# A change to a kernel

A Trainium2 kernel in Tile for eight cores. Each change is traced through the code before it is run; then its result is given, and at the end why.

## The inputs

From the reference program:

~~~python
D_MODEL = 1024
BATCH = 1
SEQ = 512
DEPTH = 2
CONV_WIDTH = 512
CONV_KSIZE = 3
ATTN_HEADS = 8
HEAD_DIM = 64
ATTN_WIDTH = ATTN_HEADS * HEAD_DIM
IDX_HEADS = 8
IDX_DIM = 64
INDEX_TOPK = 256
Q_BLOCK = 128
ROPE_THETA = 10000.0
POOL_WINDOWS = (2, 4, 8, 16)
POOL_GROUPS = 4
POOL_WIDTH = 512
POOL_GROUP_DIM = POOL_WIDTH // POOL_GROUPS
N_BRANCHES = 3
RMS_EPS = 1e-6
IN_SPLITS = (CONV_WIDTH, CONV_WIDTH, CONV_WIDTH, CONV_WIDTH,
             ATTN_WIDTH, ATTN_WIDTH, ATTN_WIDTH, ATTN_WIDTH,
             IDX_HEADS * IDX_DIM, IDX_DIM, IDX_HEADS,
             POOL_WIDTH, POOL_WIDTH,
             N_BRANCHES * D_MODEL)
IN_WIDTH = 4 * CONV_WIDTH + 4 * ATTN_WIDTH + IDX_HEADS * IDX_DIM + IDX_DIM + IDX_HEADS + 2 * POOL_WIDTH + N_BRANCHES * D_MODEL
kernel_name = "hybrid_gated_conv_dsa_pool_trunk"
_drawn_inputs = setup_float32
def setup_float32(seed: int = 0) -> dict:
    key = jax.random.key(0)
    ks = jax.random.split(key, 13)
    f32 = jnp.float32
    L = DEPTH
    return {
        "x": jax.random.normal(ks[0], (BATCH, SEQ, D_MODEL), f32),
        "norm_g": 1.0 + 0.1 * jax.random.normal(ks[1], (L, D_MODEL), f32),
        "w_in": jax.random.normal(ks[2], (L, D_MODEL, IN_WIDTH), f32) * D_MODEL ** -0.5,
        "conv_w": jax.random.normal(ks[3], (L, CONV_KSIZE, CONV_WIDTH), f32) * CONV_KSIZE ** -0.5,
        "w_out_conv": jax.random.normal(ks[4], (L, CONV_WIDTH, D_MODEL), f32) * CONV_WIDTH ** -0.5,
        "q_norm_g": 1.0 + 0.1 * jax.random.normal(ks[5], (L, HEAD_DIM), f32),
        "k_norm_g": 1.0 + 0.1 * jax.random.normal(ks[6], (L, HEAD_DIM), f32),
        "w_out_attn": jax.random.normal(ks[7], (L, ATTN_WIDTH, D_MODEL), f32) * ATTN_WIDTH ** -0.5,
        "pool_w": jax.random.normal(ks[8], (L, POOL_GROUPS, POOL_GROUP_DIM, POOL_GROUP_DIM), f32) * POOL_GROUP_DIM ** -0.5,
        "pool_scale": 1.0 + 0.1 * jax.random.normal(ks[9], (L, POOL_WIDTH), f32),
        "w_out_pool": jax.random.normal(ks[10], (L, POOL_WIDTH, D_MODEL), f32) * POOL_WIDTH ** -0.5,
        "w_o": jax.random.normal(ks[11], (L, D_MODEL, D_MODEL), f32) * D_MODEL ** -0.5,
    }
def setup_float32(seed=0):
    import zlib
    import numpy as np
    out = dict(_drawn_inputs(seed))
    spreads = {}
    factors = {'q_norm_g': 6.33, 'k_norm_g': 7.092}
    for name, (base, spread) in spreads.items():
        noise = np.random.default_rng([zlib.crc32(name.encode()), seed]).standard_normal(out[name].shape)
        drawn = base * np.exp(spread * noise) if base else spread * noise
        out[name] = __import__('jax').numpy.asarray(drawn.astype(out[name].dtype))
    for name, factor in factors.items():
        out[name] = (out[name] * factor).astype(out[name].dtype)
    return out
def setup_inputs():
    return {k: jnp.asarray(v).astype(jnp.bfloat16) for k, v in setup_float32(0).items()}
~~~

## The kernel

This version passes the check below. Parts that the changes do not touch are left out, as marked.

~~~python
from contextlib import nullcontext
import math
import numpy as np
import ml_dtypes
from concourse import mybir
import concourse.bass as bass
from concourse.libnrt import CoreAddress, logical_to_physical_core_id, get_dma_mask_from_physical as mask
A = mybir.AluOpType
F = mybir.ActivationFunctionType
X = mybir.AxisListType
bf = mybir.dt.bfloat16
f16 = mybir.dt.float16
f32 = mybir.dt.float32
f8 = mybir.dt.float16
G = [list(range(8))]
NEG = -1e30
def input_shard_spec():
    return {"x": (None, ("core_a", "core_b", "hbm"), None)}
def _tables():
    inv = 1.0 / (10000.0 ** (np.arange(0, 64, 2, dtype=np.float32) / np.float32(64)))
    ang = np.arange(512, dtype=np.float32)[:, None] * inv[None, :].astype(np.float32)
    c, s = np.cos(ang).T, np.sin(ang).T
    C = np.concatenate([c, c, c, c], 0).astype(np.float32)
    S = np.concatenate([-s, s, -s, s], 0).astype(np.float32)
# ... lines 25 to 45 left out
def kernel(tc, ins, outs):
# ... lines 47 to 55 left out
    with tc.sbuf_pool(name="cst", bufs=1) as K, tc.sbuf_pool(name="wts", bufs=1) as W, \
            tc.sbuf_pool(name="act", bufs=1) as P, tc.sbuf_pool(name="tmp", bufs=1) as T, \
            tc.psum_pool(name="psc", bufs=4) as QS, tc.psum_pool(name="ppj", bufs=4) as QP:
        def ld(shape, src, dt, name, pool=K):
            t = pool.tile(shape, dt, name=name)
            nc.sync.dma_start(out=t[:], in_=src)
            return t
        def exchange(dst, src, stream, behind=None, **pat):
            slots = 20 if not opened else 1
            opened.append(stream)
            with (tc.issue_after(behind.ins) if behind is not None else nullcontext()), tc.collective(replica_groups=G, shared_outs=[dst], sems=slots, stream=f"{stream}{len(opened)}") as cc:
                r = cc.sems[-1]
                inc = cc.remote_dma_broadcast_einops(dst, src, remote_sem=r, **pat)
                trig.append(cc.triggers[-1])
                return cc.wait_inc(r, inc, acquire=[dst])
        mhalf = K.tile([128, 8], f32, name="mhalf")
        nc.vector.memset(mhalf[:], -0.5)
        warmed = T.tile([128, 1], f32, name="warmed")
        nc.scalar.activation(out=warmed[:], in_=mhalf[:, 0:1], func=F.Square)
        hh = P.tile([128, 8, 64], f16, name="hh")
        nc.vector.memset(hh[:], 0.0)
        ones = K.tile([128, 1], f32, name="ones")
        nc.vector.memset(ones[:], 1.0)
        idb = K.tile([128, 128], bf, name="idb")
        nc.scalar.dma_start(out=idb[:], in_=dident[:, :])
        x_own = ld([64, 1024], ins["x"][0], bf, "x_own")
        stg0 = K.tile([16, 128], bf, name="stg0")
        nc.scalar.dma_start(out=stg0[:], in_=ins["norm_g"][:, :].rearrange("l (k p) -> (l k) p", p=128))
        pid_act = nc.scalar.partition_id()
        tb = K.tile([128, 384], f32, name="tb")
        nc.scalar.dma_start(out=tb[:], in_=dcore[bass.ds(pid_act, 1)].rearrange("a p f -> (a p) f"))
        Co, So, cmask = tb[:, 0:64], tb[:, 64:128], tb[:, 128:384]
        idt = K.tile([128, 128], f32, name="idt")
        nc.gpsimd.tensor_copy(idt[:], idb[:])
        permt = K.tile([128, 128], f32, name="permt")
        hv2 = lambda z: z.rearrange("p (g h d) -> p g h d", g=2, h=2)
        nc.gpsimd.tensor_copy(hv2(permt[:]), hv2(idt[:])[:, :, ::-1, :])
        selt = K.tile([128, 2, 64], f16, name="selt")
        stg = K.tile([32, 128], bf, name="stg")
        nc.vector.memset(stg[:], 0.0)
        gnb = K.tile([128, 2, 2, 64], bf, name="gnb")
        chain = []
        opened = []
        trig = []
        gate = [None]
        deep = [3]
        def stream(dst, src):
            depth = deep[0]
            d = nc.sync.dma_start(out=dst, in_=src)
            if len(chain) >= depth:
                after(d, chain[-depth])
            if gate[0] is not None:
                after(d, gate[0])
                gate[0] = None
            chain.append(d)
        def after(d, e):
            tc.add_manual_dep(d.ins, e.ins.name, mybir.DependencyInfo(mybir.DependencyClass.Sync, mybir.DependencyReason.DATA), reason="pace")
# ... lines 113 to 115 left out
        def load(l, *names):
            w, wi = wl[l], w_in[l]
            def piece(t, lo, start, n, k0=0, k1=8):
                src = wi[:, k0:k1, start:start + n] if isinstance(start, int) else wi[:, k0:k1, bass.ds(start, n)]
                stream(t[:, k0:k1, lo:lo + n], src)
            for nm in names:
                if nm == "idx":
                    w["ikw"] = W.tile([128, 8, 72], bf, name=f"wikw{l}")
                    w["idx"] = W.tile([128, 8, 512], bf, name=f"widx{l}", tag="widxA" if l == 0 else "widxB")
                    w["ikr"] = W.tile([128, 8, 2, 64], bf, name=f"wikr{l}", tag="wikr")
                    piece(w["ikw"], 0, 4608, 72)
                    for k in range(0, 8, 2):
                        piece(w["idx"], 0, 4096, 512, k, k + 2)
                elif nm in ("kq", "cA", "cB", "ag"):
                    w[nm] = W.tile([128, 8, 128], bf, name=f"w{nm}{l}")
                    for i, c in enumerate({"kq": (2560, 2048), "cA": (512, 0), "cB": (1024, 1536), "ag": (3584, 5192)}[nm]):
                        piece(w[nm], 64 * i, pid * 64 + c, 64)
                elif nm == "uv":
                    w["uv"] = W.tile([128, 8, 192], bf, name=f"wuv{l}")
                    piece(w["uv"], 0, grp * 128 + 4680, 128)
                elif nm == "v":
                    piece(w["uv"], 128, pid * 64 + 3072, 64)
                elif nm == "mg":
                    w["mg"] = W.tile([128, 8, 384], bf, name=f"wmg{l}")
                    for k in (0, 4):
                        piece(w["mg"], 0, pid * 384 + 5704, 384, k, k + 4)
                elif nm == "pw":
                    w["pw"] = W.tile([128, 64], bf, name=f"wpw{l}")
                    stream(w["pw"][:], ins["pool_w"][l, bass.ds(grp, 1), :, bass.ds(half * 64, 64)].rearrange("g c d -> (g c) d"))
                else:
                    key = {"oc": "w_out_conv", "op": "w_out_pool", "oa": "w_out_attn"}.get(nm, "w_o")
                    lo, hi = {"wo": (0, l), "wo2": (l, 7), "wo3": (7, 8)}.get(nm, (0, 4))
                    if key == "w_o":
                        src = ins[key][l].rearrange("(k p) n -> p k n", p=128)
                    else:
                        src = ins[key][l].rearrange("(p k) n -> p k n", k=4)
                    if lo == 0:
                        w[nm] = W.tile([128, 8 if nm == "wo" else 4, 1024], bf, name=f"w{nm}")
                    for k in range(lo, hi):
                        stream(w[nm[:2]][:, k], src[:, k])
        def rotate(l):
            eng = nc.gpsimd
            src, dst = wl[l]["ikw"][:, :, 0:64], wl[l]["ikr"]
            eng.tensor_copy(dst[:, :, 0, :], src)
            eng.tensor_copy(dst[:, :, 1, :].rearrange("p k (h d) -> p k h d", h=2), src.rearrange("p k (h d) -> p k h d", h=2)[:, :, ::-1, :])
# ... lines 161 to 163 left out
        ropet = K.tile([128, 2, 4, 64], f32, name="ropet")
        bandt = K.tile([128, 272], f16, name="bandt")
        def small_tables():
            stream(ropet[:], drope[:, :, :, :])
            for i, key in enumerate(("k_norm_g", "q_norm_g")):
                nc.sync.dma_start(out=gnb[:, :, i, :], in_=ins[key][:, :].unsqueeze(0).to_broadcast([128, 2, 64]))
            nc.sync.dma_start(out=stg[18:24, 0:64], in_=ins["conv_w"][:, :, bass.ds(pid * 64, 64)].rearrange("l j c -> (l j) c"))
            nc.sync.dma_start(out=stg[24:26, 64:128], in_=ins["pool_scale"][:, bass.ds(pid * 64, 64)])
            nc.sync.dma_start(out=bandt[:], in_=dband[bass.ds(pid, 1)].rearrange("a p f -> (a p) f"))
        jt = QS.tile([128, 512], f32, name="sc")
        def keep(n, pt):
            for _ in range(n):
                nc.tensor.matmul(pt[:], hh[:, 0:2, :].rearrange("p a b -> p (a b)"), hh[:].rearrange("p a b -> p (a b)"), start=True, stop=True)
        fl = lambda z: z.rearrange("p a b -> p (a b)")
        keep(6, jt)
        gt = K.tile([128, 32], f32, name="gt")
        xT = K.tile([128, 8, 64], f32, name="xT0")
        rotate(0)
        id16 = K.tile([128, 128], f16, name="id16")
        id2 = K.tile([128, 128], f32, name="id2")
        idh = K.tile([128, 128], f16, name="idh")
        def idents():
            nc.gpsimd.tensor_scalar(out=id16[:], in0=idt[:], scalar1=0.5, scalar2=None, op0=A.mult)
            nc.gpsimd.tensor_scalar(out=id2[:], in0=idt[:], scalar1=2.0, scalar2=None, op0=A.mult)
            for a in range(2):
                nc.gpsimd.tensor_scalar(out=selt[:, a, :], in0=idt[:, 64 * a:64 * a + 64], scalar1=1024.0, scalar2=None, op0=A.mult)
            nc.gpsimd.tensor_copy(idh[:], idt[:])
        def tables0():
            pg2 = QP.tile([128, 32], bf, name="pj")
            nc.tensor.transpose(pg2[:], stg[:], idb[0:32, 0:32])
            nc.scalar.activation(out=gt[:, 16:32], in_=pg2[:, 16:32], func=F.Copy, scale=0.5)
            for i in range(6):
                nc.scalar.activation(out=cdiag[:, i, :], in_=idt[0:64, 0:64], func=F.Copy, scale=gt[0:64, 18 + i:19 + i])
        def tables(l):
            nc.gpsimd.tensor_scalar(out=gnb[:, l, 1, :], in0=gnb[:, l, 1, :], scalar1=0.125, scalar2=None, op0=A.mult)
            for i in range(2):
                nc.gpsimd.tensor_tensor(out=rg[:, l, 0, :, i, :], in0=ropet[:, 0], in1=gnb[:, l, i, :].unsqueeze(1).to_broadcast([128, 4, 64]), op=A.mult)
                gr = gnb[:, l, i, :].rearrange("p (h d) -> p h d", h=2)[:, ::-1, :]
                nc.gpsimd.tensor_tensor(out=rg[:, l, 1, :, i, :].rearrange("p b (h d) -> p b h d", h=2), in0=ropet[:, 1].rearrange("p b (h d) -> p b h d", h=2), in1=gr.unsqueeze(1).to_broadcast([128, 4, 2, 32]), op=A.mult)
        rg = K.tile([128, 2, 2, 4, 2, 64], f32, name="rg")
        cdiag = K.tile([64, 6, 64], f16, name="cdiag")
        def layer(l, xT):
            w = wl[l]
            last = l == 1
            xg = T.tile([128, 8, 64], f32, name="xg", tag="f", bufs=6)
            xh = P.tile([128, 8, 64], f16, name="xh")
            xl = P.tile([128, 8, 64], f16, name="xl")
            hs = [slice(0, 4), slice(4, 8)]
            gl = gt[:, l * 8:l * 8 + 8]
            jt2 = QS.tile([128, 512], f32, name="sc")
            if not last:
                pg = QP.tile([128, 16], bf, name="pj")
                nc.tensor.transpose(pg[:], stg0[:], idb[0:16, 0:16])
                nc.vector.tensor_copy(gt[:, 0:16], pg[:])
                px = QP.tile([128, 8, 64], bf, name="pj")
                for k in range(8):
                    nc.tensor.transpose(px[:, k, :], x_own[:, k * 128:(k + 1) * 128], idb[0:64, 0:64])
            ssum = T.tile([64, 1], f32, name="ssum")
            if last:
                sq = T.tile([128, 8, 64], f32, name="sq", tag="f", bufs=6)
                pst = QP.tile([64, 1], f32, name="pj")
                for h in hs:
                    nc.scalar.activation(out=sq[:, h], in_=xT[:, h], func=F.Square)
                keep(2, jt2)
                for k in range(8):
                    nc.tensor.matmul(pst[:], sq[:, k, :], ones[:], start=k == 0, stop=k == 7)
            else:
                pst = ssum
                sq = T.tile([64, 1024], bf, name="sq", tag="f", bufs=6)
                nc.scalar.activation(out=sq[:], in_=x_own[:], func=F.Square, accum_out=ssum[:])
            ms = T.tile([64, 1], f32, name="ms")
            rs = T.tile([64, 1], f32, name="rs")
            def rstd():
                nc.vector.tensor_scalar(out=ms[:], in0=pst[:], scalar1=1.0 / 1024, scalar2=1e-6, op0=A.mult, op1=A.add)
                nc.gpsimd.tensor_tensor(out=rs[:], in0=ms[:], in1=mhalf[0:64, 0:1], op=A.pow)
            for h in hs:
                nc.vector.tensor_tensor(out=xg[:, h], in0=(xT if last else px)[:, h], in1=gl[:, h].unsqueeze(2).to_broadcast([128, 4, 64]), op=A.mult)
            for h in hs:
                nc.scalar.copy(out=xh[:, h], in_=xg[:, h])
            if not last:
                nc.scalar.copy(out=xT[:], in_=px[:])
                rstd()
            for h in hs:
                nc.vector.tensor_tensor(out=xl[:, h], in0=xg[:, h], in1=xh[:, h], op=A.subtract)
            if last:
                rstd()
            if not last:
                keep(3, jt2)
            wx = w["idx"]
            pik = QP.tile([128, 64], f32, name="pj")
            for n, hx in enumerate((xh, xl)):
                for k in range(8):
                    nc.tensor.matmul(pik[:], w["ikr"][:, k].rearrange("p a d -> p (a d)"), hx[:, k, :], start=n + k == 0, stop=n + k == 8)
            k1 = T.tile([64, 64], f32, name="k1")
            nc.vector.tensor_tensor(out=k1[:], in0=pik[0:64, :], in1=Co[0:64, :], op=A.mult)
            k2 = T.tile([64, 64], f32, name="k2")
            nc.vector.tensor_tensor(out=k2[:], in0=pik[64:128, :], in1=So[64:128, :], op=A.mult)
            nc.vector.tensor_tensor(out=k1[:], in0=k1[:], in1=k2[:], op=A.add)
            pis = [QS.tile([128, 2, 64], f32, name="sc") for _ in range(2)]
            p32 = T.tile([128, 4, 64], f32, name="p32")
            piw = QP.tile([128, 8], f32, name="pj")
            prs = QP.tile([128, 64], f32, name="pj")
            def iproj(ks, j2):
                for k in ks:
                    for j in range(2):
                        for n, hx in enumerate((xh, xl)):
                            c = (2 * j2 + j) * 128
                            nc.tensor.matmul(pis[j2][:, j, :], wx[:, k, c:c + 128], hx[:, k, :], start=k + j + n == 0, stop=k + j + n == 9)
            def iweights():
                for par in range(2):
                    for n, hx in enumerate((xh, xl)):
                        for k in range(8):
                            nc.tensor.matmul(piw[64 * par:64 * par + 64, :], hx[:, k, :], w["ikw"][:, k, 64:72], start=n + k == 0, stop=n + k == 8)
            if last:
                iproj(range(4), 0)
            nc.tensor.matmul(prs[:], rs[:].to_broadcast([64, 128]), idt[0:64, 0:64], start=True, stop=True)
            if last:
                iproj(range(4, 8), 0)
                iproj(range(8), 1)
            else:
                for k in (0, 2, 4):
                    for j2 in range(2):
# ... lines 286 to 288 left out
            k3 = T.tile([128, 64], f32, name="k3")
            for a in range(2):
                nc.vector.tensor_tensor(out=k3[64 * a:64 * a + 64, :], in0=k1[:], in1=prs[64 * a:64 * a + 64, :], op=A.mult)
            ikx = P.tile([128, 2, 64], f16, name="ikx")
            nc.vector.tensor_copy(ikx[:, 0, :], k3[:])
            nc.vector.tensor_tensor(out=ikx[:, 1, :], in0=k3[:], in1=ikx[:, 0, :], op=A.subtract)
            IK = P.tile([128, 2, 8, 64], f16, name="IK")
            exchange(IK[:], ikx[:], "ik", repeat="R p c t -> S p c R t")
            gate[0] = nc.vector.tensor_tensor(out=hh[:], in0=xg[:], in1=prs[:].unsqueeze(1).to_broadcast([128, 8, 64]), op=A.mult)
            hT = P.tile([128, 8, 8, 64], f16, name="hT", tag="hT")
            exchange(hT[:], hh[:], "h", repeat="R p k t -> S p k R t")
            if last:
                deep[0] = 6
                load(1, "v", "ag", "pw", "cA", "cB", "mg", "oc", "op", "oa", "wo")
            else:
                deep[0] = 5
                load(0, "uv", "v", "pw")
                small_tables()
                load(0, "ag", "cA", "cB", "mg", "oc", "op", "oa", "wo")
                deep[0] = 3
            hTf = hT[:].rearrange("p k r t -> p k (r t)")
            if last:
                with tc.issue_after(trig[-1].ins):
                    nc.gpsimd.memset(OX, 0.0)
            if not last:
                with tc.issue_after(trig[-1].ins):
                    idents()
                    tables(0)
            t1 = T.tile([128, 4, 64], f32, name="t1")
            t2 = T.tile([128, 4, 64], f32, name="t2")
            iqx = P.tile([128, 2, 4, 64], f16, name="iqx")
            iwa = P.tile([128, 8], f32, name="iwa")
            def fold_t():
                pt = QP.tile([128, 8, 128], bf, name="pj")
                for k in range(8):
                    nc.tensor.transpose(pt[:, k, :], w["uv"][:, k, 0:128], idb[:])
                return pt
            def fold_c(pt):
                wuT = T.tile([128, 8, 128], bf, name="wuT", tag="f", bufs=6)
                for h in range(2):
                    nc.scalar.copy(out=wuT[:, 4 * h:4 * h + 4], in_=pt[:, 4 * h:4 * h + 4])
                return wuT
            bc = lambda z: z[:].unsqueeze(1).to_broadcast([128, 2, 64])
            js = [slice(0, 2), slice(2, 4)]
            prots = [QS.tile([128, 2, 64], f32, name="sc") for _ in range(2)]
            for hf, jj in enumerate(js):
                nc.scalar.copy(out=p32[:, jj], in_=pis[hf][:])
                nc.tensor.matmul(fl(prots[hf][:]), permt[:], fl(p32[:, jj]), start=True, stop=True)
            iweights()
            nc.scalar.copy(out=iwa[:], in_=piw[:])
            V = lambda o, a, b, op: nc.vector.tensor_tensor(out=o, in0=a, in1=b, op=op)
            ja, jb = js
            V(t1[:, ja], p32[:, ja], bc(Co), A.mult)
            V(t2[:, ja], prots[0][:], bc(So), A.mult)
            V(t1[:, jb], p32[:, jb], bc(Co), A.mult)
            V(iqx[:, 0, ja], t1[:, ja], t2[:, ja], A.add)
            V(t2[:, jb], prots[1][:], bc(So), A.mult)
            V(t1[:, ja], t1[:, ja], iqx[:, 0, ja], A.subtract)
            V(iqx[:, 0, jb], t1[:, jb], t2[:, jb], A.add)
            V(iqx[:, 1, ja], t1[:, ja], t2[:, ja], A.add)
            V(t1[:, jb], t1[:, jb], iqx[:, 0, jb], A.subtract)
            V(iqx[:, 1, jb], t1[:, jb], t2[:, jb], A.add)
            accs = [cmask, None]
            for h in range(8):
                j, r0 = h // 2, 64 * (h % 2)
                ps = QS.tile([128, 256], f32, name="sc")
                for n, (a, b) in enumerate(((0, 0), (1, 0), (0, 1))):
                    for g in range(2):
                        nc.tensor.matmul(ps[64 * g:64 * g + 64, :], iqx[r0:r0 + 64, a, j, :], IK[r0:r0 + 64, b, 4 * g:4 * g + 4].rearrange("p r t -> p (r t)"), start=n == 0, stop=n == 2)
                rl = T.tile([128, 256], f32, name="rl", bufs=3)
                nc.scalar.activation(out=rl[:], in_=ps[:], func=F.Relu)
                nacc = T.tile([128, 256], f32, name=f"acc{h % 2}", bufs=2)
                if accs[h % 2] is None:
                    nc.vector.tensor_scalar(out=nacc[:], in0=rl[:], scalar1=iwa[:, h:h + 1], scalar2=None, op0=A.mult)
                else:
                    nc.vector.scalar_tensor_tensor(out=nacc[:], in0=rl[:], scalar=iwa[:, h:h + 1], in1=accs[h % 2][:], op0=A.mult, op1=A.add)
                accs[h % 2] = nacc
                if last and h == 4:
                    put = fold_t()
            sco = P.tile([128, 256], f32, name="sco")
            nc.vector.tensor_tensor(out=sco[:], in0=accs[0][:], in1=accs[1][:], op=A.add)
            wk = T.tile([128, 256], f32, name="wk")
            top = T.tile([128, 128], f32, name="top")
# ... lines 372 to 377 left out
            mx = T.tile([128, 128], f32, name="mx")
            for a in range(2):
                nc.vector.scalar_tensor_tensor(out=mx[64 * a:64 * a + 64, :], in0=top[0:64, :], scalar=-1e29, in1=top[64:128, ::-1], op0=A.max, op1=A.max)
            thr = T.tile([128, 1], f32, name="thr")
            nc.vector.tensor_reduce(out=thr[:], in_=mx[:], axis=X.X, op=A.min)
            mb = P.tile([128, 256], f16, name="mb")
            mbi = nc.vector.tensor_scalar(out=mb[:], in0=sco[:], scalar1=thr[:], scalar2=-28672.0, op0=A.is_lt, op1=A.mult)
            def proj(nm, c0=0, ks=range(8), pt=None):
                if pt is None:
                    pt = QP.tile([128, 512], f32, name="pj")
                for k in ks:
                    nc.tensor.matmul(pt[:], w[nm][:, k, c0:c0 + 128], hTf[:, k, :], start=k == 0, stop=k == 7)
                return pt
            pk = QP.tile([128, 4, 2, 64], f32, name="pj")
            for i in range(4):
                for k in range(8):
                    nc.tensor.matmul(fl(pk[:, i]), hTf[:, k, 128 * i:128 * i + 128], w["kq"][:, k, :], start=k == 0, stop=k == 7)
            kqs = T.tile([128, 4, 2, 64], f32, name="kqs", tag="f", bufs=6)
            nc.scalar.copy(out=kqs[:], in_=pk[:])
            mss = T.tile([128, 4, 2], f32, name="mss")
            junk = T.tile([128, 64], f32, name="junk")
            wuT = fold_c(put if last else fold_t())
            wpp = W.tile([128, 8, 64], f16, name="wpp")
            vus = [P.tile([128, 4, 64], f16, name=f"vu{a}") for a in range(2)]
            def vu(a):
                pv = QP.tile([128, 4, 64], f32, name="pj")
                for i in range(4):
                    for k in range(8):
                        nc.tensor.matmul(pv[:, i, :], hTf[:, k, 128 * i:128 * i + 128], wpp[:, k, :] if a else w["uv"][:, k, 128:192], start=k == 0, stop=k == 7)
                nc.scalar.copy(out=vus[a][:], in_=pv[:])
            vu(0)
            pwp = QP.tile([128, 8, 64], f32, name="pj")
            for k in range(8):
                nc.tensor.matmul(pwp[:, k, :], wuT[:, k, :], w["pw"][:], start=True, stop=True)
            nc.scalar.copy(out=wpp[:], in_=pwp[:])
            for i in range(4):
                for b in range(2):
                    nc.scalar.activation(out=junk[:], in_=kqs[:, i, b, :], func=F.Square, accum_out=mss[:, i, b:b + 1])
            pa = proj("ag")
            ms2 = T.tile([128, 4, 2], f32, name="ms2")
            nc.gpsimd.tensor_scalar(out=ms2[:], in0=mss[:], scalar1=1.0 / 64, scalar2=1e-6, op0=A.mult, op1=A.add)
            rss = T.tile([128, 4, 2], f32, name="rss")
            nc.gpsimd.tensor_tensor(out=fl(rss[:]), in0=fl(ms2[:]), in1=mhalf[:], op=A.pow)
            u1 = T.tile([128, 4, 2, 64], f32, name="u1", tag="f", bufs=6)
            nc.gpsimd.tensor_tensor(out=u1[:], in0=kqs[:], in1=rg[:, l, 0], op=A.mult)
            u2 = T.tile([128, 4, 2, 64], f32, name="u2", tag="f", bufs=6)
# ... lines 424 to 427 left out
            kqx = T.tile([128, 4, 5, 64], f16, name="kqx")
            ta = T.tile([128, 512], f16, name="ta")
            nc.scalar.activation(out=ta[:], in_=pa[:], func=F.Tanh, scale=0.5)
            pas = T.tile([128, 512], f16, name="pas")
# ... lines 432 to 438 left out
            pm = QP.tile([128, 512], f32, name="pj")
# ... lines 440 to 443 left out
            pms = T.tile([128, 512], f16, name="pms")
# ... lines 445 to 448 left out
            sg = T.tile([128, 512], f16, name="sg")
            nc.gpsimd.tensor_tensor(out=sg[:], in0=ta[:], in1=pas[:], op=A.mult)
            yc = P.tile([128, 512], f16, name="yc")
            yci = nc.gpsimd.tensor_tensor(out=yc[64:128, :], in0=pms[64:128, :], in1=sg[64:128, :], op=A.mult)
            YC = P.tile([128, 4, 64], f16, name="YC")
            exchange(YC[:], yc[64:128, :], "yc", behind=yci, rearrange="R (b k) (S t) -> S (R b) k t", sizes={"b": 16})
            cA = T.tile([128, 512], f32, name="cA", tag="f", bufs=6)
            nc.scalar.copy(out=cA[:], in_=pA[:])
            mgs = [P.tile([128, 512], f16, name=f"mg{b}") for b in range(3)]
            def mgt(b, pt):
                nc.scalar.activation(out=mgs[b][:], in_=pt[:], func=F.Tanh, scale=0.5)
            pmg0 = proj("mg", 0)
            pkT = QP.tile([128, 2, 512], f16, name="pj")
            pkL = QP.tile([64, 512], f16, name="pj")
# ... lines 463 to 467 left out
            kqT = P.tile([128, 2, 512], f16, name="kqT")
            klT = P.tile([64, 512], f16, name="klT")
            cB = T.tile([128, 512], f32, name="cB", tag="f", bufs=6)
            nc.scalar.copy(out=cB[:], in_=pB[:])
            tg = T.tile([128, 512], f16, name="tg")
# ... lines 473 to 477 left out
            z = T.tile([128, 514], f16, name="z")
            nc.gpsimd.memset(z[:, 0:2], 0.0)
            nc.gpsimd.tensor_tensor(out=z[:, 2:514], in0=cA[:], in1=cB[:], op=A.mult)
            gb = T.tile([64, 512], f16, name="gb")
            gbi = nc.gpsimd.tensor_tensor(out=gb[:], in0=tg[64:128, :], in1=z[64:128, 2:514], op=A.mult)
            MG = P.tile([128, 8, 3, 64], f16, name="MG")
            MGq = MG[:].rearrange("p r j t -> p (r j t)")
            def mgx(b, behind):
                exchange(MG[:, :, b, :], mgs[b][:], f"mg{b}", behind=behind, rearrange="R p (S t) -> S p R t")
            MB = P.tile([128, 8, 256], f16, name="MB")
# ... lines 488 to 492 left out
            pc = QP.tile([64, 512], f32, name="pj")
            for j in range(3):
                nc.tensor.matmul(pc[:], cdiag[:, 3 * l + j, :], z[0:64, j:j + 512], start=j == 0, stop=j == 2)
            pcs = T.tile([64, 512], f16, name="pcs")
            nc.scalar.copy(out=pcs[:], in_=pc[:])
            ya = P.tile([64, 512], f16, name="ya")
# ... lines 499 to 502 left out
            YA = P.tile([128, 4, 64], f16, name="YA")
# ... lines 504 to 507 left out
            for i in order:
                n = 128 * (i + 1)
                pss[i] = QS.tile([128, 512], f32, name="sc")
                nc.tensor.matmul(pss[i][:, 0:n], kqT[:, 1, 128 * i:128 * i + 128], kqT[:, 0, 0:n], start=True, stop=False)
            for i in order:
                n = 128 * (i + 1)
                nc.tensor.matmul(pss[i][:, 0:n], kqT[0:64, 1, 128 * i:128 * i + 128], klT[:, 0:n], start=False, stop=False)
            pmg1 = QP.tile([128, 512], f32, name="pj")
            fill = iter(range(8))
            def mg1(n):
                for _ in range(n):
                    k = next(fill)
                    nc.tensor.matmul(pmg1[:], w["mg"][:, k, 128:256], hTf[:, k, :], start=k == 0, stop=k == 7)
            pre = 2 if last else 0
            mg1(pre)
            for i in order:
                n = 128 * (i + 1)
                for par in range(2):
                    for a in range((n + 255) // 256):
                        c1 = min(256, n - 256 * a)
                        nc.tensor.matmul(pss[i][64 * par:64 * par + 64, 256 * a:256 * a + c1], selt[:, a, :], MB[:, 2 * i + par, 0:c1], start=False, stop=256 * (a + 1) >= n)
            mgt(2, pmg2)
            mgx(2, yai)
            nms, pes, rsums, ptl, pTs = {}, {}, {}, {}, {}
            def amax(i):
                n = 128 * (i + 1)
                nms[i] = T.tile([128, 1], f32, name="nm", bufs=4)
                nc.vector.tensor_reduce(out=nms[i][:], in_=pss[i][:, 0:n], axis=X.X, op=A.max, negate=True)
                pes[i] = T.tile([128, n], f16, name=f"pe{i}")
                rsums[i] = T.tile([128, 1], f32, name="rsum", bufs=4)
                nc.scalar.activation(out=pes[i][:], in_=pss[i][:, 0:n], func=F.Exp, bias=nms[i][:], scale=1.0, accum_out=rsums[i][:])
            def adiag(i):
                ri = T.tile([128, 1], f32, name="ri", bufs=4)
                nc.vector.reciprocal(ri[:], rsums[i][:])
                dg = T.tile([128, 128], f16, name="dg", bufs=4)
                nc.vector.tensor_scalar(out=dg[:], in0=id16[:], scalar1=ri[:], scalar2=None, op0=A.mult)
                pt = QP.tile([128, 4, 128], f32, name="pj") if i > 1 else QS.tile([128, 4, 128], f32, name="sc")
                ptl[i] = pt[:, 0:i + 1]
                for k in range(i + 1):
                    nc.tensor.matmul(ptl[i][:, k, :], pes[i][:, 128 * k:128 * k + 128], dg[:], start=True, stop=True)
            yo = P.tile([64, 512], f16, name="yo")
            def apv(i):
                c = slice(128 * i, 128 * i + 128)
                pv = QS.tile([64, 128], f32, name="sc")
                for k in range(i + 1):
                    nc.tensor.matmul(pv[:], vus[0][:, k, :], pTs[i][:, k, :], start=k == 0, stop=k == i)
                return nc.vector.tensor_tensor(out=yo[:, c], in0=pv[:], in1=sg[0:64, c], op=A.mult)
            def oproj(wt, y, d0, n):
                po = QP.tile([128, n, 64], f32, name="pj")
                for d in range(n):
                    for k in range(4):
                        nc.tensor.matmul(po[:, d, :], wt[:, k, 128 * (d0 + d):128 * (d0 + d) + 128], y[:, k, :], start=k == 0, stop=k == 3)
                return po
            def gated(b, po, mm, c):
                nc.vector.scalar_tensor_tensor(out=mm[:, c], in0=MGq[:, 512 * b:512 * b + 512][:, c], scalar=1.0, in1=fl(po[:]), op0=A.add, op1=A.mult)
            def tcopy(i, copy=nc.scalar.copy):
                pTs[i] = T.tile([128, i + 1, 128], f16, name=f"pT{i}")
                copy(out=pTs[i][:], in_=ptl[i])
            for i in order:
                amax(i)
            mg1(6 - pre)
            pos2 = [oproj(w["op"], YC, 0, 4)] if last else []
            adiag(3)
            mg1(1)
            adiag(2)
            mg1(1)
            tcopy(3)
            adiag(1)
# ... lines 576 to 583 left out
            YB = P.tile([128, 4, 64], f16, name="YB")
            exchange(YB[:], yo[:], "yb", rearrange="R (b k) (S t) -> S (R b) k t", sizes={"b": 16})
            load(l, "wo3")
            if not last:
                load(1, "idx", "kq", "uv")
                with tc.issue_after(trig[-1].ins):
                    rotate(1)
            mms = [T.tile([128, 512], f16, name=f"mm{b}", tag="f", bufs=6) for b in range(3)]
            mer = T.tile([128, 512], f16, name="mac", tag="f", bufs=6)
            mrg = T.tile([128, 8, 64], f16, name="mrg", tag="pooled")
            cs = [slice(0, 256), slice(256, 512)]
            for hf, c in enumerate(cs):
                gated(2, pos2[hf] if hf < len(pos2) else oproj(w["op"], YC, 4 * hf, 4), mms[2], c)
            pos = [oproj(w["oc"], YA, 4 * hf, 4) for hf in range(2)]
            for hf, c in enumerate(cs):
                gated(0, pos[hf], mms[0], c)
            pos = [oproj(w["oa"], YB, 4 * hf, 4) for hf in range(2)]
            def merge(out_t, a, b, c):
                nc.vector.tensor_tensor(out=out_t[:, c], in0=a[:, c], in1=b[:, c], op=A.add)
            mrgf = fl(mrg[:])
            merge(mer, mms[0], mms[2], cs[0])
            gated(1, pos[0], mms[1], cs[0])
            merge(mer, mms[0], mms[2], cs[1])
            merge(mrgf, mms[1], mer, cs[0])
            gated(1, pos[1], mms[1], cs[1])
            merge(mrgf, mms[1], mer, cs[1])
            if not last:
                xn = K.tile([128, 8, 64], f32, name="xT1")
                pws = [QP.tile([128, 4, 64], f32, name="pj") for _ in range(2)]
                for kh in range(2):
                    for dh in range(2):
                        for k in range(4 * kh, 4 * kh + 4):
                            for d in range(4):
                                nc.tensor.matmul(pws[dh][:, d, :], w["wo"][:, k, 512 * dh + 128 * d:512 * dh + 128 * d + 128], mrg[:, k, :], start=k + d == 0, stop=k + d == 10)
                for dh in range(2):
                    nc.vector.scalar_tensor_tensor(out=xn[:, 4 * dh:4 * dh + 4], in0=pws[dh][:], scalar=0.5, in1=xT[:, 4 * dh:4 * dh + 4], op0=A.mult, op1=A.add)
                return xn
            pws = []
            for g in range(2):
                pw = QP.tile([128, 256], f32, name="pj")
                pws.append(pw)
                for hf in range(2):
                    for k in range(2):
                        nc.tensor.matmul(pw[64 * hf:64 * hf + 64, 128 * k:128 * k + 128], xT[:, 4 * hf + 2 * g + k, :], id2[:], start=k == 0, stop=False)
            xo = P.tile([128, 2, 256], bf, name="xo")
            for g in range(2):
                for k in range(8):
                    for hf in range(2):
                        c = 512 * hf + 256 * g
                        nc.tensor.matmul(pws[g][64 * hf:64 * hf + 64, :], mrg[:, k, :], w["wo"][:, k, c:c + 256], start=False, stop=k == 7)
                nc.scalar.activation(out=xo[:, g], in_=pws[g][:], func=F.Copy, scale=0.5)
            return xo
        def finish(xo):
            with tc.collective(replica_groups=G, shared_outs=[OX[:, :, 1:8]], sems=2, stream="out") as cc:
                for arm in tc.SwitchCoreId([ET.Pool], n=128):
                    rank = arm.logical % 8
                    if not rank:
                        cc.wait_entry_barrier(synchronizes=[])
                        total = 0
                        for r in range(1, 8):
                            total += mask(phys(arm, r), phys(arm, 0)).bit_count()
                        for g in range(2):
                            cc.wait_inc(cc.sems[g], total, acquire=[OX[:, g, 1:8]])
                        continue
                    to = phys(arm, 0)
                    pa = CoreAddress.from_physical(to)
                    for g in range(2):
                        cc.remote_dma(OX[:, g, rank, :], xo[:, g], remote_sem=cc.sems[g], pid=pa.pnc, routing_id=pa.rid, dma_engine_mask=mask(phys(arm, rank), to))
            ov = out[0].rearrange("(r t) (h c) -> h t r c", t=64, h=2)
            for g in range(2):
                nc.vector.tensor_copy(OX[:, g, 0, :], xo[:, g])
            for g in range(2):
                for hf in range(2):
                    nc.sync.dma_start(out=ov[hf][:, :, 256 * g:256 * g + 256], in_=OX[64 * hf:64 * hf + 64, g])
        def phys(arm, r):
            return logical_to_physical_core_id(arm.logical - arm.logical % 8 + r, arm.node_id_4)
        ET = mybir.EngineType
        with tc.manual_schedule(engines={ET.PE, ET.DVE, ET.Activation, ET.SP}):
            x1 = layer(0, xT)
            OXt = W.tile([128, 8, 512], bf, name="OX", tag="widxA")
            OX = OXt[:].rearrange("p a b -> p (a b)").rearrange("p (g r c) -> p g r c", g=2, r=8)
            xo = layer(1, x1)
        finish(xo)
~~~

## The check

Each version is built for the chip and then run in the instruction-level simulator with its race detector on. The run must end, and the outputs must be finite and agree with the reference within bounds. A version can fail by a data race, a semaphore race, a deadlock, NaN or inf, wrong values, a read of memory that it has not written, or a refusal by the build. The simulator fills memory that was never written with NaN and refuses most reads of bytes that still belong to an earlier tile. Tile gives a tile its slot at its first write; tiles of one tag take their slots in the order in which the code first writes them, while other ready work may be reordered; a deadlock over slots is found when the kernel is built.

## Change 1, to the kernel above

~~~diff
--- before.py
+++ after.py
@@ -78,7 +78,8 @@
         nc.vector.memset(ones[:], 1.0)
         idb = K.tile([128, 128], bf, name="idb")
         nc.scalar.dma_start(out=idb[:], in_=dident[:, :])
-        x_own = ld([64, 1024], ins["x"][0], bf, "x_own")
+        x_own = K.tile([64, 1024], bf, name="x_own", tag="xown")
+        nc.sync.dma_start(out=x_own[:], in_=ins["x"][0])
         stg0 = K.tile([16, 128], bf, name="stg0")
         nc.scalar.dma_start(out=stg0[:], in_=ins["norm_g"][:, :].rearrange("l (k p) -> (l k) p", p=128))
         pid_act = nc.scalar.partition_id()
@@ -202,7 +203,7 @@
                 nc.gpsimd.tensor_tensor(out=rg[:, l, 1, :, i, :].rearrange("p b (h d) -> p b h d", h=2), in0=ropet[:, 1].rearrange("p b (h d) -> p b h d", h=2), in1=gr.unsqueeze(1).to_broadcast([128, 4, 2, 32]), op=A.mult)
         rg = K.tile([128, 2, 2, 4, 2, 64], f32, name="rg")
         cdiag = K.tile([64, 6, 64], f16, name="cdiag")
-        def layer(l, xT):
+        def layer(l, xT, update):
             w = wl[l]
             last = l == 1
             xg = T.tile([128, 8, 64], f32, name="xg", tag="f", bufs=6)
@@ -222,11 +223,8 @@
             if last:
                 sq = T.tile([128, 8, 64], f32, name="sq", tag="f", bufs=6)
                 pst = QP.tile([64, 1], f32, name="pj")
-                for h in hs:
-                    nc.scalar.activation(out=sq[:, h], in_=xT[:, h], func=F.Square)
-                keep(2, jt2)
-                for k in range(8):
-                    nc.tensor.matmul(pst[:], sq[:, k, :], ones[:], start=k == 0, stop=k == 7)
+                xtok = K.tile([128, 2, 256], f32, name="xtok", tag="xown")
+                nc.gpsimd.memset(xtok[64:128], 0.0)
             else:
                 pst = ssum
                 sq = T.tile([64, 1024], bf, name="sq", tag="f", bufs=6)
@@ -236,10 +234,23 @@
             def rstd():
                 nc.vector.tensor_scalar(out=ms[:], in0=pst[:], scalar1=1.0 / 1024, scalar2=1e-6, op0=A.mult, op1=A.add)
                 nc.gpsimd.tensor_tensor(out=rs[:], in0=ms[:], in1=mhalf[0:64, 0:1], op=A.pow)
-            for h in hs:
+            for n, h in enumerate(hs):
+                if last:
+                    update(n)
+                    nc.scalar.activation(out=sq[:, h], in_=xT[:, h], func=F.Square)
                 nc.vector.tensor_tensor(out=xg[:, h], in0=(xT if last else px)[:, h], in1=gl[:, h].unsqueeze(2).to_broadcast([128, 4, 64]), op=A.mult)
-            for h in hs:
-                nc.scalar.copy(out=xh[:, h], in_=xg[:, h])
+                if last:
+                    nc.scalar.copy(out=xh[:, h], in_=xg[:, h])
+                    if not n:
+                        for k in range(4):
+                            nc.tensor.matmul(jt2[0:64, 128 * k:128 * k + 128], xT[:, k, :], idt[:], start=True, stop=True)
+            if last:
+                for k in range(8):
+                    nc.tensor.matmul(pst[:], sq[:, k, :], ones[:], start=k == 0, stop=k == 7)
+                nc.scalar.copy(out=xtok[0:64], in_=jt2[0:64, :].rearrange("p (g c) -> p g c", g=2))
+            else:
+                for h in hs:
+                    nc.scalar.copy(out=xh[:, h], in_=xg[:, h])
             if not last:
                 nc.scalar.copy(out=xT[:], in_=px[:])
                 rstd()
@@ -269,8 +280,8 @@
                         for n, hx in enumerate((xh, xl)):
                             c = (2 * j2 + j) * 128
                             nc.tensor.matmul(pis[j2][:, j, :], wx[:, k, c:c + 128], hx[:, k, :], start=k + j + n == 0, stop=k + j + n == 9)
-            def iweights():
-                for par in range(2):
+            def iweights(par):
+                if True:
                     for n, hx in enumerate((xh, xl)):
                         for k in range(8):
                             nc.tensor.matmul(piw[64 * par:64 * par + 64, :], hx[:, k, :], w["ikw"][:, k, 64:72], start=n + k == 0, stop=n + k == 8)
@@ -307,9 +318,6 @@
                 load(0, "ag", "cA", "cB", "mg", "oc", "op", "oa", "wo")
                 deep[0] = 3
             hTf = hT[:].rearrange("p k r t -> p k (r t)")
-            if last:
-                with tc.issue_after(trig[-1].ins):
-                    nc.gpsimd.memset(OX, 0.0)
             if not last:
                 with tc.issue_after(trig[-1].ins):
                     idents()
@@ -318,9 +326,8 @@
             t2 = T.tile([128, 4, 64], f32, name="t2")
             iqx = P.tile([128, 2, 4, 64], f16, name="iqx")
             iwa = P.tile([128, 8], f32, name="iwa")
-            def fold_t():
-                pt = QP.tile([128, 8, 128], bf, name="pj")
-                for k in range(8):
+            def fold_t(ks, pt):
+                for k in ks:
                     nc.tensor.transpose(pt[:, k, :], w["uv"][:, k, 0:128], idb[:])
                 return pt
             def fold_c(pt):
@@ -334,21 +341,25 @@
             for hf, jj in enumerate(js):
                 nc.scalar.copy(out=p32[:, jj], in_=pis[hf][:])
                 nc.tensor.matmul(fl(prots[hf][:]), permt[:], fl(p32[:, jj]), start=True, stop=True)
-            iweights()
+                iweights(hf)
             nc.scalar.copy(out=iwa[:], in_=piw[:])
             V = lambda o, a, b, op: nc.vector.tensor_tensor(out=o, in0=a, in1=b, op=op)
             ja, jb = js
             V(t1[:, ja], p32[:, ja], bc(Co), A.mult)
             V(t2[:, ja], prots[0][:], bc(So), A.mult)
-            V(t1[:, jb], p32[:, jb], bc(Co), A.mult)
+            if last:
+                iqi = nc.gpsimd.tensor_tensor(out=t1[:, jb], in0=p32[:, jb], in1=bc(Co), op=A.mult)
+            else:
+                V(t1[:, jb], p32[:, jb], bc(Co), A.mult)
             V(iqx[:, 0, ja], t1[:, ja], t2[:, ja], A.add)
+            V(t1[:, ja], t1[:, ja], iqx[:, 0, ja], A.subtract)
             V(t2[:, jb], prots[1][:], bc(So), A.mult)
-            V(t1[:, ja], t1[:, ja], iqx[:, 0, ja], A.subtract)
+            V(iqx[:, 1, ja], t1[:, ja], t2[:, ja], A.add)
             V(iqx[:, 0, jb], t1[:, jb], t2[:, jb], A.add)
-            V(iqx[:, 1, ja], t1[:, ja], t2[:, ja], A.add)
             V(t1[:, jb], t1[:, jb], iqx[:, 0, jb], A.subtract)
             V(iqx[:, 1, jb], t1[:, jb], t2[:, jb], A.add)
             accs = [cmask, None]
+            put = QP.tile([128, 8, 128], bf, name="pj") if last else None
             for h in range(8):
                 j, r0 = h // 2, 64 * (h % 2)
                 ps = QS.tile([128, 256], f32, name="sc")
@@ -363,8 +374,11 @@
                 else:
                     nc.vector.scalar_tensor_tensor(out=nacc[:], in0=rl[:], scalar=iwa[:, h:h + 1], in1=accs[h % 2][:], op0=A.mult, op1=A.add)
                 accs[h % 2] = nacc
-                if last and h == 4:
-                    put = fold_t()
+                if last and h in (4, 6):
+                    fold_t(range(2 * h - 8, 2 * h - 4), put)
+                if last and h == 0:
+                    with tc.issue_after(iqi.ins):
+                        nc.gpsimd.memset(OX, 0.0)
             sco = P.tile([128, 256], f32, name="sco")
             nc.vector.tensor_tensor(out=sco[:], in0=accs[0][:], in1=accs[1][:], op=A.add)
             wk = T.tile([128, 256], f32, name="wk")
@@ -396,7 +410,7 @@
             nc.scalar.copy(out=kqs[:], in_=pk[:])
             mss = T.tile([128, 4, 2], f32, name="mss")
             junk = T.tile([128, 64], f32, name="junk")
-            wuT = fold_c(put if last else fold_t())
+            wuT = fold_c(put or fold_t(range(8), QP.tile([128, 8, 128], bf, name="pj")))
             wpp = W.tile([128, 8, 64], f16, name="wpp")
             vus = [P.tile([128, 4, 64], f16, name=f"vu{a}") for a in range(2)]
             def vu(a):
@@ -518,8 +532,6 @@
                 for _ in range(n):
                     k = next(fill)
                     nc.tensor.matmul(pmg1[:], w["mg"][:, k, 128:256], hTf[:, k, :], start=k == 0, stop=k == 7)
-            pre = 2 if last else 0
-            mg1(pre)
             for i in order:
                 n = 128 * (i + 1)
                 for par in range(2):
@@ -565,7 +577,7 @@
                 copy(out=pTs[i][:], in_=ptl[i])
             for i in order:
                 amax(i)
-            mg1(6 - pre)
+            mg1(6)
             pos2 = [oproj(w["op"], YC, 0, 4)] if last else []
             adiag(3)
             mg1(1)
@@ -594,17 +606,27 @@
             cs = [slice(0, 256), slice(256, 512)]
             for hf, c in enumerate(cs):
                 gated(2, pos2[hf] if hf < len(pos2) else oproj(w["op"], YC, 4 * hf, 4), mms[2], c)
+            def merge(out_t, a, b, c):
+                nc.vector.tensor_tensor(out=out_t[:, c], in0=a[:, c], in1=b[:, c], op=A.add)
+            def residual(k):
+                nc.tensor.matmul(pws[k // 2][64:128, 128 * (k % 2):128 * (k % 2) + 128], xT[:, 4 + k, :], id2[:], start=k % 2 == 0, stop=False)
+            mrgf = fl(mrg[:])
             pos = [oproj(w["oc"], YA, 4 * hf, 4) for hf in range(2)]
+            if last:
+                pws = [QS.tile([128, 256], f32, name="sc") for _ in range(2)]
+                residual(0)
+                residual(1)
             for hf, c in enumerate(cs):
                 gated(0, pos[hf], mms[0], c)
+                if not hf:
+                    merge(mer, mms[0], mms[2], c)
             pos = [oproj(w["oa"], YB, 4 * hf, 4) for hf in range(2)]
-            def merge(out_t, a, b, c):
-                nc.vector.tensor_tensor(out=out_t[:, c], in0=a[:, c], in1=b[:, c], op=A.add)
-            mrgf = fl(mrg[:])
-            merge(mer, mms[0], mms[2], cs[0])
+            if last:
+                residual(2)
+                residual(3)
             gated(1, pos[0], mms[1], cs[0])
+            merge(mrgf, mms[1], mer, cs[0])
             merge(mer, mms[0], mms[2], cs[1])
-            merge(mrgf, mms[1], mer, cs[0])
             gated(1, pos[1], mms[1], cs[1])
             merge(mrgf, mms[1], mer, cs[1])
             if not last:
@@ -615,23 +637,16 @@
                         for k in range(4 * kh, 4 * kh + 4):
                             for d in range(4):
                                 nc.tensor.matmul(pws[dh][:, d, :], w["wo"][:, k, 512 * dh + 128 * d:512 * dh + 128 * d + 128], mrg[:, k, :], start=k + d == 0, stop=k + d == 10)
-                for dh in range(2):
+                def update(dh):
                     nc.vector.scalar_tensor_tensor(out=xn[:, 4 * dh:4 * dh + 4], in0=pws[dh][:], scalar=0.5, in1=xT[:, 4 * dh:4 * dh + 4], op0=A.mult, op1=A.add)
-                return xn
-            pws = []
-            for g in range(2):
-                pw = QP.tile([128, 256], f32, name="pj")
-                pws.append(pw)
-                for hf in range(2):
-                    for k in range(2):
-                        nc.tensor.matmul(pw[64 * hf:64 * hf + 64, 128 * k:128 * k + 128], xT[:, 4 * hf + 2 * g + k, :], id2[:], start=k == 0, stop=False)
+                return xn, update
             xo = P.tile([128, 2, 256], bf, name="xo")
             for g in range(2):
                 for k in range(8):
                     for hf in range(2):
                         c = 512 * hf + 256 * g
-                        nc.tensor.matmul(pws[g][64 * hf:64 * hf + 64, :], mrg[:, k, :], w["wo"][:, k, c:c + 256], start=False, stop=k == 7)
-                nc.scalar.activation(out=xo[:, g], in_=pws[g][:], func=F.Copy, scale=0.5)
+                        nc.tensor.matmul(pws[g][64 * hf:64 * hf + 64, :], mrg[:, k, :], w["wo"][:, k, c:c + 256], start=hf + k == 0, stop=k == 7)
+                nc.vector.scalar_tensor_tensor(out=xo[:, g], in0=pws[g][:], scalar=0.5, in1=xtok[:, g], op0=A.mult, op1=A.add)
             return xo
         def finish(xo):
             with tc.collective(replica_groups=G, shared_outs=[OX[:, :, 1:8]], sems=2, stream="out") as cc:
@@ -659,8 +674,8 @@
             return logical_to_physical_core_id(arm.logical - arm.logical % 8 + r, arm.node_id_4)
         ET = mybir.EngineType
         with tc.manual_schedule(engines={ET.PE, ET.DVE, ET.Activation, ET.SP}):
-            x1 = layer(0, xT)
+            x1, update = layer(0, xT, None)
             OXt = W.tile([128, 8, 512], bf, name="OX", tag="widxA")
             OX = OXt[:].rearrange("p a b -> p (a b)").rearrange("p (g r c) -> p g r c", g=2, r=8)
-            xo = layer(1, x1)
+            xo = layer(1, x1, update)
         finish(xo)
~~~

### Trace

**1. Hunks in order.**
- `x_own` becomes a plain K tile, tag `xown`, [64,1024] bf.
- `layer` gains `update`.
- Last layer: squares and `keep(2, jt2)` are removed from the `sq` block; `xtok` [128,2,256] f32, tag `xown`, gets a Pool memset on 64:128.
- The `hs` loop calls `update(n)`, squares, makes `xh`, and transposes four chunks into `jt2`; ACT copies them to `xtok[0:64]`.
- `iweights(par)` is split in two. The OX memset moves to h == 0. `fold_t` takes `ks, pt`.
- One rope product goes to Pool and the DVE order shifts.
- `put` is filled at h = 4 and 6. `pre` is dropped.
- Merges are reordered. Final `pws` move from tag `pj` to `sc`, with `residual`.
- `xo` is formed on DVE from `pws` and `xtok`. `update` is returned from layer 0.

**2. `xown` slot.** `x_own` takes 1024·2 = 2048 B per partition and `xtok` 2·256·4 = 2048 B, so the slot does not grow. Is `x_own` still read when `xtok` is first written? Its readers are layer 0's eight `px` transposes and the Square with `accum_out=ssum`. The memset sits in layer 1 and waits for that release. Mixed partition counts in one tag already occur in `f` (`sq` [64,1024] beside `xg` [128,8,64]).

**3. Who writes `xtok` before its read?** Rows 64:128 come from `nc.gpsimd.memset(xtok[64:128], 0.0)`, rows 0:64 from the ACT copy of `jt2[0:64, :]`. `xtok[:, g]` is read only at `xo`, so both writes are tracked producers. No unwritten row remains.

**4. `update` binding.** In layer 0 the parameter is None and `if last:` skips the call; `def update(dh)` then rebinds it. Its closure holds layer 0's `xT`, `pws`, `xn`. In layer 1 the parameter is that closure, while `xT` there is `xn`. First trip: `update(0)` writes xn[:,0:4], then the Square, `xg` and the four transposes read chunks 0..3. Second trip: `update(1)` writes 4:8 before its readers. Nothing reads `xn` earlier, since the old squares were removed.

**5. PSUM slots around the layer boundary.** Layer 0's two `pws` now stay in `pj` until the updates. `pst` is first written after both updates in code; `pj` has four slots, and the earlier `pos` tiles are freed by `gated(1, ...)`. Can PE wait for itself? The pst matmuls need `sq`, which needs the DVE updates, which need matmuls already issued on PE. No cycle. In `sc`, layer 1 writes `jt2`, two `pis`, two `prots`: five tiles. The fifth needs a free slot: `jt2`'s is freed by the ACT xtok copy, which precedes the p32 copies on ACT and reads what earlier PE matmuls wrote. It closes.

**6. `jt2` values.** Each matmul is lhsT xT[:,k,:] [128,64] and rhs idt [128,128], giving tokens × channels at columns 128k, k = 0..3: 512 f32, exactly one bank. Each has `start=True`; per the Trainium skill's PSUM page this clears bits over the bank but not data, so earlier columns survive. Viewed as (g c), column 256g + c is channel 256g + c, the old hf = 0 chunk 2g + k.

**7. Residual on rows 64:128.** k = 0: `pws[0][64:128, 0:128]`, start=True. k = 1: columns 128:256, start=False on cleared bits, so it overwrites. k = 2, 3 do the same in `pws[1]`. The source `xT[:, 4 + k, :]` equals the old 4·1 + 2g + k'.
Does the later `start=hf + k == 0` wipe it? At hf = 0, k = 0 the output is rows 0:64, so the zero region is quadrants 0 and 1 only. At hf = 1, k = 0 start is False, so the product is added to 2x. Rows 0:64 hold only the product. Then 0.5·pws + xtok gives x + 0.5·product on both halves: old value restored.

**8. `sc` slots for the final `pws`.** The preceding `sc` tiles are the small adiag and apv tiles, read by earlier ACT and DVE instructions that produce `yo`, already needed by the YB exchange. The residual matmuls on PE wait only for those. The skill's VectorE page allows at most one PSUM tensor input; `xo` has `pws[g]` in PSUM and `xtok` in SBUF, legal.

**9. `iweights(hf)` and query rope.** PE order is prots[0], piw rows 0:64, prots[1], piw rows 64:128. Each par starts with start=True in its own quadrants, so neither clears the other; `iwa` is copied after both. `piw` is first written after `prs`, as before. On DVE, for ja: iqx[0] = t1 + t2, t1 −= iqx[0], then iqx[1] = t1 + t2; jb follows likewise. The Pool product writes t1[:,jb] from SBUF f32 operands, with no PSUM, before its DVE reader. Could Pool hold it behind a wait needing iqx? The `ik` and `h` triggers depend on `ikx` and `hh`, earlier on DVE, so peers are not blocked by iqx.

**10. OX memset.** It moves behind `iqi`. The slot `widxA` belonged to layer 0's `widx0`, whose readers are in layer 0. The remote writes are in `finish`, whose collective names OX[:,:,1:8] as `shared_outs` and comes after the memset in code; rank 0 takes part by `wait_entry_barrier`. Removing the issue edge to the `h` trigger removes no data ordering.

**11. `put`, `mg1`, merges.** h = 4 gives range(0,4), h = 6 gives range(4,8): all eight chunks before `fold_c(put or ...)`. In layer 0 `put` is None and the fold is built there. `mg1`: 6 + 1 + 1 = 8, matching `iter(range(8))`; the first-write order in `pj` (`pmg1`, `pos2`, adiag) is unchanged. In `f`, first writes remain mms2, mms0, mer, mms1. `mer` cs[0] is written after `gated(0)` cs[0]; `mer` cs[1] precedes its mrg merge. Both halves are complete before the `wo` matmuls.

**12. Unseen lines.** Lines 286–288, 372–377 and 576–583 are left out; the verdict rests on the printed code.

**13. Weighing.** The riskiest new access is the accumulation onto residual data in `pws[g][64:128]` after a start on the same bank; it is closed by `pws[g][64 * hf:64 * hf + 64, :]` with `hf + k == 0`, disjoint quadrants. The reused `xown` slot closes by its release. No fault remains in the traced code, so the forecast is that this version passes.

Verdict before the run: it passes the check (chance of passing: 85 in 100).

### Result

The version passed the check.

## Why change 1 passed

A near version read memory that it had not written, or went out of bounds:

~~~text
concourse.bass_interp.WorkerFailure: Worker process crashed during simulation: 1 (exit code 1), 2 (exit code 1), 3 (exit code 1), 4 (exit code 1), 5 (exit code 1), 6 (exit code 1), 7 (exit code 1), 8 (exit code 1)
Worker 1 raised RuntimeError: Attempt to read data for sbuf tensor xT1_1112 (id: 151) accessed memory that's uninitialized
(The other workers' errors are in this exception's `raised`, and on stderr.)
~~~

From that version to this one:

~~~diff
--- before.py
+++ after.py
@@ -226,8 +226,4 @@
                 xtok = K.tile([128, 2, 256], f32, name="xtok", tag="xown")
                 nc.gpsimd.memset(xtok[64:128], 0.0)
-                for k in range(4):
-                    nc.tensor.matmul(jt2[0:64, 128 * k:128 * k + 128], xT[:, k, :], idt[:], start=True, stop=True)
-                for k in range(8):
-                    nc.tensor.matmul(pst[:], sq[:, k, :], ones[:], start=k == 0, stop=k == 7)
             else:
                 pst = ssum
@@ -246,5 +242,10 @@
                 if last:
                     nc.scalar.copy(out=xh[:, h], in_=xg[:, h])
-            if last:
+                    if not n:
+                        for k in range(4):
+                            nc.tensor.matmul(jt2[0:64, 128 * k:128 * k + 128], xT[:, k, :], idt[:], start=True, stop=True)
+            if last:
+                for k in range(8):
+                    nc.tensor.matmul(pst[:], sq[:, k, :], ones[:], start=k == 0, stop=k == 7)
                 nc.scalar.copy(out=xtok[0:64], in_=jt2[0:64, :].rearrange("p (g c) -> p g c", g=2))
             else:
~~~

The easiest place to break is the reading of layer 0's deferred result. `x1, update = layer(0, xT, None)` hands layer 1 a tile `xn` (name `xT1`) that nothing has written yet. Its only writer, `update(dh)`, now runs inside layer 1's `for n, h in enumerate(hs):` loop.

Each read must therefore come after the call that fills its half. `update(0)` writes `xn[:, 0:4]`; the Square, the `xg` product and the four `jt2` matmuls under `if not n:` read only chunks 0 to 3. `update(1)` writes 4:8 before the second Square and `xg`. The `pst` matmuls over all eight `sq` chunks come after the loop.

In the near version the `jt2` and `pst` matmuls stood in the `sq` block, ahead of that loop. No write to `xn` preceded the `xT[:, k, :]` read, so no dependency could be recorded, and the run reported uninitialized `xT1_1112`. The differing lines show that code order creates the dependency here.

The other risk is `start=hf + k == 0` over a bank holding the residual. The Trainium skill's PSUM page limits the clear to the written quadrants. The bits of rows 0:64 are cleared; rows 64:128 keep theirs, so products add to the residual.

On a chip. No chip run of this version is shown, and a pass in the simulator leaves that open.

The trace in hindsight. Step 4 decided it: it put `update(0)` and `update(1)` each ahead of the reads of the half of `xn` that it writes, and a read ahead of its write is the fault the near version shows. Steps 6 and 7 rightly close the PSUM bits, and their channel counts hold.

Step 8 goes beyond the printed code in "The preceding `sc` tiles are the small adiag and apv tiles, read by earlier ACT and DVE instructions that produce `yo`": layer 1's `residual(0)` is written after these, but lines between `adiag(1)` and `YB` are left out, so the full list of `sc` tiles and readers is not printed. That step rested on them. Step 8 also names the wrong page: the limit of one PSUM tensor input for a VectorE instruction is stated on the PSUM page, not the VectorE page, and the limit itself holds. The pass settles the slot doubt for the build, and step 2's mixed partition counts in `xown`.

To carry over. When a tile's write is deferred into a closure run by a later stage, check that every read of each half stands after the call that writes it in code order, since a read placed earlier gets no dependency on that write.
